# A change to a kernel

A Trainium2 kernel in raw Bass. Each change is traced through the code before it is run; then its result is given, and at the end why.

## The inputs

From the reference program:

~~~python
D_MODEL = 1024
BATCH = 1
SEQ = 256
DEPTH = 2
N_META = 16
A_HEADS = 8
A_HEAD_DIM = 64
KV_LATENT = 128
IDX_HEADS = 8
IDX_DIM = 64
TOPK_MAX = 256
Q_BLOCK = 128
R_HEADS = 4
R_QK_DIM = 64
R_V_DIM = 128
R_CHUNK = 128
ROPE_BASE = 10000.0
N_EXPERTS = 64
N_GROUPS = 8
TOP_GROUPS = 4
TOP_K = 8
D_EXPERT = 256
D_SHARED = 256
ROUTE_SCALE = 2.5
MOE_BLOCK = 128
DN_ALPHA = (2 * DEPTH) ** 0.25
DN_BETA = (8 * DEPTH) ** -0.25
EPS = 1e-6
IN_COLS = (A_HEADS * A_HEAD_DIM, KV_LATENT, IDX_HEADS * IDX_DIM, IDX_DIM, IDX_HEADS,
           R_HEADS * R_QK_DIM, R_HEADS * R_QK_DIM, R_HEADS * R_V_DIM, R_HEADS * R_V_DIM)
D_IN = sum(IN_COLS)
SPLIT_POINTS = tuple(int(v) for v in np.cumsum(IN_COLS)[:-1])
V_COL_START = SPLIT_POINTS[6]
V_COL_END = SPLIT_POINTS[7]
MIX_WIDTH = A_HEADS * A_HEAD_DIM + R_HEADS * R_V_DIM
kernel_name = "hymba_dsa_retnet_deepnorm_moe"
_drawn_inputs = setup_inputs
def setup_inputs(seed: int = 0) -> dict:
    key = jax.random.key(seed)
    ks = jax.random.split(key, 24)
    L = DEPTH
    def nrm(k, shape, scale):
        return jax.random.normal(k, shape, jnp.float32) * scale
    x = nrm(ks[0], (BATCH, SEQ, D_MODEL), 1.0)
    meta_tokens = nrm(ks[1], (N_META, D_MODEL), 1.0)
    w_in = nrm(ks[2], (L, D_MODEL, D_IN), D_MODEL ** -0.5)
    w_in = w_in.at[:, :, V_COL_START:V_COL_END].multiply(DN_BETA)
    w_uk = nrm(ks[3], (L, A_HEADS, A_HEAD_DIM, KV_LATENT), KV_LATENT ** -0.5)
    w_uv = nrm(ks[4], (L, A_HEADS, KV_LATENT, A_HEAD_DIM), KV_LATENT ** -0.5 * DN_BETA)
    kv_norm_w = 1.0 + nrm(ks[5], (L, KV_LATENT), 0.02)
    ret_norm_w = 1.0 + nrm(ks[6], (L, R_HEADS * R_V_DIM), 0.02)
    w_o = nrm(ks[7], (L, MIX_WIDTH, D_MODEL), MIX_WIDTH ** -0.5 * DN_BETA)
    ln1_g = 1.0 + nrm(ks[8], (L, D_MODEL), 0.02)
    ln1_b = nrm(ks[9], (L, D_MODEL), 0.02)
    w_router = nrm(ks[10], (L, D_MODEL, N_EXPERTS), D_MODEL ** -0.5)
    router_bias = nrm(ks[11], (L, N_EXPERTS), 0.01)
    w_gate = nrm(ks[12], (L, N_EXPERTS, D_MODEL, D_EXPERT), D_MODEL ** -0.5)
    w_up = nrm(ks[13], (L, N_EXPERTS, D_MODEL, D_EXPERT), D_MODEL ** -0.5)
    w_down = nrm(ks[14], (L, N_EXPERTS, D_EXPERT, D_MODEL), D_EXPERT ** -0.5 * DN_BETA)
    ws_gate = nrm(ks[15], (L, D_MODEL, D_SHARED), D_MODEL ** -0.5)
    ws_up = nrm(ks[16], (L, D_MODEL, D_SHARED), D_MODEL ** -0.5)
    ws_down = nrm(ks[17], (L, D_SHARED, D_MODEL), D_SHARED ** -0.5 * DN_BETA)
    ln2_g = 1.0 + nrm(ks[18], (L, D_MODEL), 0.02)
    ln2_b = nrm(ks[19], (L, D_MODEL), 0.02)
    return {"x": x, "meta_tokens": meta_tokens, "w_in": w_in, "w_uk": w_uk, "w_uv": w_uv,
            "kv_norm_w": kv_norm_w, "ret_norm_w": ret_norm_w, "w_o": w_o,
            "ln1_g": ln1_g, "ln1_b": ln1_b, "w_router": w_router, "router_bias": router_bias,
            "w_gate": w_gate, "w_up": w_up, "w_down": w_down,
            "ws_gate": ws_gate, "ws_up": ws_up, "ws_down": ws_down,
            "ln2_g": ln2_g, "ln2_b": ln2_b}
def setup_inputs(seed=0):
    import zlib
    import numpy as np
    out = dict(_drawn_inputs(seed))
    spreads = {}
    factors = {'kv_norm_w': 8.0, 'ret_norm_w': 3.068}
    for name, (base, spread) in spreads.items():
        noise = np.random.default_rng([zlib.crc32(name.encode()), seed]).standard_normal(out[name].shape)
        drawn = base * np.exp(spread * noise) if base else spread * noise
        out[name] = __import__('jax').numpy.asarray(drawn.astype(out[name].dtype))
    for name, factor in factors.items():
        out[name] = (out[name] * factor).astype(out[name].dtype)
    return out
~~~

## The kernel

This version passes the check below. Parts that the changes do not touch are left out, as marked.

~~~python
from contextlib import ExitStack
import numpy as np
import concourse.bass as bass
from concourse import mybir
F32 = mybir.dt.float32
I32 = mybir.dt.int32
ALU = mybir.AluOpType
ACT = mybir.ActivationFunctionType
AX = mybir.AxisListType.X
D = 1024
SEQ = 256
DEPTH = 2
META = 16
T = META + SEQ
# ... lines 15 to 18 left out
E, GROUPS, TOP_GROUPS = 64, 8, 4
F = 256
# ... lines 21 to 23 left out
KC = D // 128
CHUNKS = [(0, 16), (16, 128), (144, 128)]
KEYS = [16, 144, 272]
CAP = 64
# ... lines 28 to 34 stand in the diff
V, KEY, QI, QA, QK, G = range(6)
IN_COLS = [(1736, 2248), None, (640, 1152), (0, 512), (1224, 1736), (2248, 2760)]
KEY_PARTS = [(512, 640, 0), (1152, 1224, 128)]
KEY_W = 200
QUERIES = [[0, 1, 2], [1, 2]]
FIRST = [0, META]
def tally(rows):
    at, tables = 0, []
# ... lines 43 to 69 left out
NORMS = [(0, 0), (0, 1), (1, 0), (1, 1)]
NORM_ORDER = dict(TURN_ORDER)
NORM_ORDER[(1, 1)] = [1, 2]
NORM = dict(zip(NORMS, tally([NORM_ORDER[i] for i in NORMS])))
# ... lines 74 to 78 left out
OUT_BANKS = [(7,), (2, 3), (0, 1)]
SUM_BANKS = [(4,), (0, 1), (2, 3)]
EXTRA_SUMS = [EXTRA * len(row) for row in SUM_ORDER]
SCORED = [3, 5]
SHARED = tally([[1, 2] + ([0] if l == 0 else []) for l in range(DEPTH)])
# ... lines 84 to 86 left out
RET_BANK = {1: 4, 2: 5, 0: 6}
# ... lines 88 to 93 left out
JOB_BASE = [0, 17]
LATENT = [[(0, [0])] + [(g + 1, list(range(1 + 4 * g, 5 + 4 * g))) for g in range(4)],
# ... lines 96 to 102 stand in the diff
    c = {"ident": np.eye(128), "ones": np.ones((128, 128)), "alpha": ALPHA * np.eye(128)}
    half = R_QK // 2
    inv = (np.float32(10000.0) ** (-np.arange(half, dtype=np.float32) / np.float32(half))).astype(np.float32)
    cos, sin = np.zeros((128, 3, half)), np.zeros((128, 3, half))
    for n, (t0, w) in enumerate(CHUNKS):
# ... lines 108 to 114 left out
    c["decay0"] = np.concatenate([np.where(np.arange(32)[:, None] < META, f[0:32], 0.0) for f in fall], axis=0)
    c["causal"] = np.concatenate([np.where(np.arange(KEYS[n])[None, :] <= CHUNKS[n][0] + p[:, None], 0.0, NEG)
                                  for n in (1, 2)], axis=1)
# ... lines 118 to 124 stand in the diff
    with ctx:
        def sb(name, shape, dt=F32):
            return ctx.enter_context(nc.sbuf_tensor(name, shape, dt))
        def sem(name):
            return ctx.enter_context(nc.semaphore(name))
        def per_layer(name):
            return [sem(f"{name}_{l}") for l in range(DEPTH)]
        bank = [ctx.enter_context(nc.psum_tensor(f"bank{i}", [128, 512], F32)) for i in range(8)]
        ring = sb("ring", [128, 6, 4096])
        const = sb("const", [128, N_CONST])
        h_tok = sb("h_tok", [128, 3, D])
# ... lines 136 to 140 left out
        wuv = sb("wuv", [128, 8, 64])
        wr = sb("wr", [128, KC * E])
        kvn_w = sb("kvn_w", [128, LAT])
# ... lines 144 to 150 stand in the diff
        ret_stats = sb("ret_stats", [128, 12, 6])
        ret_mv = sb("ret_mv", [128, 12, 2])
        ret_var = sb("ret_var", [128, 12])
# ... lines 154 to 164 left out
        REGION = 15232
        region = sb("region", [128, REGION])
        def carve(sizes):
            at, views = 0, {}
            for name, n in sizes:
                views[name] = region[:, at:at + n]
                at += n
            assert at <= REGION, at
            return views
# ... lines 174 to 193 left out
        pT = region[:, 1088:4160].rearrange("p (g j q) -> p g j q", g=2, j=3)
        decayed = region[:, 2624:4160].rearrange("p (h n) -> p h n", h=4)
        decayed0 = region[:, 1088:1088 + T]
# ... lines 197 to 211 stand in the diff
        gates = mo["gates"].rearrange("p (c e) -> p c e", c=3)
        rows3 = {n: mo[n].rearrange("p (c e) -> p c e", c=3)
                 for n in ("score", "biased", "best2", "grp", "rank", "picked", "chosen", "tmp")}
        cube = {n: mo[n].rearrange("p (c g e) -> p c g e", c=3, g=8) for n in ("best2", "gt", "eq", "biased")}
# ... lines 216 to 223 stand in the diff
            k[name] = const[:, at:at + n]
            at += n
        decay = k["decay"].rearrange("p (h n) -> p h n", h=4)
# ... lines 227 to 233 stand in the diff
        w_in_in = [sem(f"w_in_in{s}") for s in range(6)]
        v_rest_in = sem("v_rest_in")
# ... lines 236 to 298 left out
        h_ready_tok = sem("h_ready_tok")
# ... lines 300 to 302 left out
        h_stored = sem("h_stored")
        gates_stored = sem("gates_stored")
        moe_clear = sem("moe_clear")
        rows_clear = sem("rows_clear")
# ... lines 307 to 310 left out
        chosen_ready = sem("chosen_ready")
        gates_ready = sem("gates_ready")
        chosen_turned = sem("chosen_turned")
        left_ready = sem("left_ready")
        list_step = per_layer("list_step")
        list_turned = per_layer("list_turned")
        ids_ready = per_layer("ids_ready")
        idf_ready = per_layer("idf_ready")
        count_ready = sem("count_ready")
        shared_done = sem("shared_done")
        shared_sig = sem("shared_sig")
        hid_ready = sem("hid_ready")
        hid_turned = sem("hid_turned")
# ... lines 324 to 342 stand in the diff
        out_ready = sem("out_ready")
        out_stored = sem("out_stored")
# ... lines 345 to 347 left out
        def hold_here(eng, s, value):
            eng.wait_ge(s, value)
            eng.sem_inc(passed, 1)
# ... lines 351 to 363 left out
        def meta_quads(b, cols, rows=META):
# ... lines 365 to 367 left out
        def _(sp):
# ... lines 369 to 406 left out
            sp.dma_start(h_tok[0:META, 0, :], a["meta_tokens"]).then_inc(h_in[0], 16)
# ... lines 408 to 410 left out
            for l in range(DEPTH):
                sp.wait_ge(proj_done, PROJ[l]["v0"])
                load_pair(l, 0, 0, 0, 0, True)
                sp.wait_ge(proj_done, PROJ[l]["ckv"])
                load_out(l, 0)
                sp.wait_ge(proj_done, PROJ[l]["qi3"])
                load_out(l, 1)
                sp.wait_ge(proj_done, PROJ[l]["qa3"])
                load_pair(l, 0, 0, 1, 0, True)
                sp.wait_ge(proj_done, PROJ[l]["qk0"])
                load_pair(l, 0, 0, 1, 1, True)
                sp.wait_ge(proj_done, PROJ[l][PROJ_ORDER[l][-1]])
                load_pair(l, 0, 0, 1, 2, True)
                sp.wait_ge(out_a_done, l * 4 + 4)
                sp.dma_start(wsd, wsd_v[l:l + 1].rearrange("l p j n -> (l p) j n")).then_inc(ws_down_in, 16)
                sp.wait_ge(ret_turned, RET_ALL[l])
                sp.dma_start(wsgu[:, :, 0:F], wsg_v[l:l + 1].rearrange("l p (k n) -> (l p) k n", k=KC)).then_inc(ws_gate_up_in, 16)
                sp.dma_start(wsgu[:, :, F:2 * F], wsu_v[l:l + 1].rearrange("l p (k n) -> (l p) k n", k=KC)).then_inc(ws_gate_up_in, 16)
                sp.wait_ge(w_o_half_used, l + 1)
                load_pair(l, 0, 0, 0, 1, True)
# ... lines 431 to 440 stand in the diff
                    for u in range(2):
                        for part in range(3):
                            load_pair(l, 0, i, u, part, False)
# ... lines 444 to 454 left out
            for n in (1, 2):
                sp.wait_ge(out_ready, n)
                sp.dma_start(out_v[:, n - 1, :], h_tok[:, n, :]).then_inc(out_stored, 16)
            sp.wait_ge(out_stored, 32)
        @block.tensor
        def _(pe):
            ident = k["ident"]
            mm = pe.matmul
            def turn_h(event, n):
                t0, w = CHUNKS[n]
                if event == "start":
                    pe.wait_ge(h_in[n], 16)
                    rows = h_tok[0:w, n, :].rearrange("t (p k) -> t k p", k=KC)
                else:
                    pe.wait_ge(xhat_act, NORM[event][n])
                    if n:
                        pe.wait_ge(xhat_dve, NORM_HALF[event][n])
                    rows = xhat[event[1]][0:w, n, :].rearrange("t (p k) -> t k p", k=KC)
# ... lines 473 to 477 left out
            def features_ready(event, n):
                if n:
                    pe.wait_ge(hT_act, FEATURE_ACT[event][n])
                pe.wait_ge(hT_dve, FEATURE_DVE[event][n])
            def turn_lists(l, r):
# ... lines 483 to 489 stand in the diff
                    for q, o in enumerate(meta_quads(SUM_BANKS[0][0], 256)):
                        last = mm(o, selg[:, u, 0:META], y_sb[:, u, q * 256:(q + 1) * 256], start=False, stop=stop,
                                  skip_group_check=True)
                else:
                    t0, w = CHUNKS[n]
                    last = mm(bank[SUM_BANKS[n][half]][0:w, :], selg[:, u, t0:t0 + w], y_sb[:, u, half * 512:(half + 1) * 512],
# ... lines 496 to 511 stand in the diff
                        p = i * 2 + u
# ... lines 513 to 520 stand in the diff
                            if part == 1:
                                pe.wait_ge(slot_in[base + 1], arrived)
                            w = ring[:, base + part, :].rearrange("p (e k f) -> p e k f", e=2, k=KC)
                            for kk in range(KC):
                                for e in range(2):
                                    last = mm(bank[5][64 * e:64 * e + 64, part * F:(part + 1) * F],
                                              xgT[:, u, kk, 64 * e:64 * e + 64], w[:, e, kk, :],
# ... lines 528 to 578 stand in the diff
                two_pairs(PAIRS // 2 - 1, final=True)
            def last_sums(l, r, done):
                pe.wait_ge(y_ready[l], r * 64 + 64)
                pe.wait_ge(selg_ready[l], r * 32 + 32)
                for n, half in SUM_ORDER[l]:
                    scatter(l, 1, n, half, stop=True).then_inc(done, 1)
            def close_sums(l, done, value):
                hold_here(pe, done, value)
                pe.sem_inc(scattered[l], 1)
            pe.wait_ge(ident_in, 16)
            for l in range(DEPTH):
# ... lines 590 to 770 left out
                def ret_values(n):
                    t0, w = CHUNKS[n]
                    b = bank[RET_BANK[n]]
                    if n == 0:
                        for h in range(R_HEADS):
                            rows = slice(32 * h, 32 * h + 32)
# ... lines 777 to 898 left out
                def shared_down(n, pieces):
                    t0, w = CHUNKS[n]
                    pe.wait_ge(shared_ready, SHARED[l][n])
                    for at in pieces:
                        if n == 0:
                            j, parts = at, [(o, q * 256, 256) for q, o in enumerate(meta_quads(SUM_BANKS[0][0], 256))]
                        else:
                            j, half = at // 2, at % 2
                            parts = [(bank[SUM_BANKS[n][half]][0:w, :], half * 512, 512)]
                        for o, c0, cols in parts:
                            last = mm(o, hsT[:, j, t0:t0 + w], wsd[:, j, c0:c0 + cols], start=False, stop=False,
                                      skip_group_check=True)
                    return last
                pe.wait_ge(h_ready_tok, NORM[(l, 0)][2])
# ... lines 913 to 915 left out
                if l == 0:
                    pe.wait_ge(shared_sig, SHARED[l][0])
# ... lines 918 to 925 left out
                hold_here(pe, count_ready, l + 1)
                most = pe.value_load(count_i[0:1, 0:1], min_val=0, max_val=T)
                pe.wait_ge(shared_ready, SHARED[l][QUERIES[l][0] if l == 0 else 2])
                def shared_piece(at):
                    last = shared_down(2, [at])
                    if l == 0 and at >= 2:
                        last = shared_down(0, [at - 2])
                    return last
                round_(l, 0, shared_piece)
                last_sums(l, 0, sums_done)
                with pe.If(most > CAP):
                    close_sums(l, sums_done, SUMMED[l][SUM_ORDER[l][-1]])
                    with pe.Fori(1, ROUNDS) as r:
# ... lines 939 to 944 left out
        def _(act):
            def copy(o, i, s):
                act.activation(o, i, ACT.Copy).then_inc(s, 1)
            def rows_to_features(event, n):
# ... lines 949 to 955 left out
                for kk in range(4):
                    last = act.activation(hT[:, kk, t0:t0 + w], b[:, kk * w:(kk + 1) * w], ACT.Identity,
                                          scale=ln_gT[:, ph, l, kk:kk + 1], bias=ln_bT[:, ph, l, kk:kk + 1])
                last.then_inc(hT_act, 1)
            def normalise(l, ph, n):
                act.wait_ge(ln_shift_ready, NORM[(l, ph)][n])
                w = CHUNKS[n][1]
                scale, bias = ln_rstd[0:w, n:n + 1], ln_shift[0:w, n:n + 1]
# ... lines 964 to 972 left out
            def layer_norm(l, ph, between=None):
# ... lines 974 to 983 left out
                    between()
# ... lines 985 to 994 stand in the diff
                        if not (first and u == 0):
# ... lines 996 to 1010 stand in the diff
                two_pairs(PAIRS // 2 - 1, final=True)
            rows_to_features("start", 1)
            rows_to_features("start", 2)
            for l in range(DEPTH):
# ... lines 1015 to 1066 left out
                def probs(m):
                    n, h = jobs[m]
                    at = next(j for j, (_, members) in enumerate(LATENT[l]) if m in members)
# ... lines 1070 to 1074 left out
                    first = act.activation(pT[0:16, group % 2, 0, c:c + 128], b[0:16, 0:128], ACT.Copy)
# ... lines 1076 to 1117 left out
                for n in RET_ORDER[l]:
                    t0, w = CHUNKS[n]
                    act.wait_ge(ret_turned, RET[l][n])
                    turned = bank[RET_BANK[n]][:, 0:512 if n else 128].rearrange("p (c t) -> p c t", c=4)
                    copy(qkT[:, :, t0:t0 + w], turned[:, :, 0:w], ret_mix)
                def router_rows(t0, t1, part):
                    act.wait_ge(router_sums, l * 2 + part + 1)
                    copy(mo["logitT"][0:E, t0:t1], bank[4][0:E, t0:t1], router_copied)
                def scores(ns, part):
                    act.wait_ge(router_done, l * 2 + part + 1)
                    act.wait_ge(moe_clear, l + 1)
                    for n in ns:
                        w = CHUNKS[n][1]
                        act.activation(rows3["score"][0:w, n, :], bank[7][0:w, n * E:(n + 1) * E], ACT.Sigmoid).then_inc(score_ready, 1)
                layer_norm(l, 0, lambda: router_rows(lo, 144, 0))
                scores(QUERIES[l][:-1], 0)
# ... lines 1134 to 1140 stand in the diff
                    w = CHUNKS[n][1]
                    if n:
                        act.activation(hidden[n], bank[7 - n][:, 0:F], ACT.Sigmoid).then_inc(shared_sig, 1)
# ... lines 1144 to 1147 left out
                def hidden_features(n):
                    t0, w = CHUNKS[n]
                    act.wait_ge(hid_turned, SHARED[l][n])
# ... lines 1151 to 1167 left out
        def _(dve):
# ... lines 1169 to 1197 left out
            def part_stats(l, ph, n, half):
                w = CHUNKS[n][1]
                dve.wait_ge(mix_done if ph == 0 else sums_done, (MIXED if ph == 0 else SUMMED)[l][(n, half)])
                if n == 0:
                    quads = meta_quads((OUT_BANKS if ph == 0 else SUM_BANKS)[0][0], 256)
# ... lines 1203 to 1281 left out
            def last_norm(l):
# ... lines 1283 to 1288 left out
                def scale(n):
                    dve.wait_ge(ln_rstd_ready, NORM[(l, 1)][n])
                    after_steps()
                    dve.scalar_tensor_tensor(h_tok[:, n, :], xhat[1][:, n, :], ln_rstd[:, n:n + 1], ln_par[:, 1, :],
                                             ALU.mult, ALU.add).then_inc(out_ready, 1)
# ... lines 1294 to 1299 left out
            def make_lists(l, r, j0=0, j1=CAP // 8):
                left = mo["left"][0:64, FIRST[l]:T]
                for j in range(j0, j1):
                    eight = mo["list"][0:64, 8 * j:8 * j + 8]
                    dve.max(eight, left).then_inc(list_step[l], 1)
                    hold_here(dve, list_step[l], r * (CAP // 4) + 2 * j + 1)
                    dve.match_replace(left, eight, left, 0.0).then_inc(list_step[l], 1)
                    hold_here(dve, list_step[l], r * (CAP // 4) + 2 * j + 2)
            def first_lists(l):
                left = mo["left"][0:64, FIRST[l]:T]
                for j in range(CAP // 8):
                    eight = mo["list"][0:64, 8 * j:8 * j + 8]
                    dve.max(eight, left).then_inc(list_step[l], 1)
                    dve.wait_ge(list_step[l], 2 * j + 1)
                    dve.match_replace(left, eight, left, 0.0).then_inc(list_step[l], 1)
# ... lines 1315 to 1330 stand in the diff
                    make_lists(l, r)
                read_lists(l, r)
# ... lines 1333 to 1359 stand in the diff
            step(dve.memset(ret_mv[:], 1.0))
            after_steps()
            for n in (1, 2, 0):
                rows_to_features("start", n)
            for l in range(DEPTH):
# ... lines 1365 to 1370 left out
                dve.tensor_scalar(wi[:, 1:3, :], bank[6][:, 72:216].rearrange("p (c n) -> p c n", c=2)[:, :, 64:72],
                                  I_HEADS ** -0.5, None, ALU.mult).then_inc(wi_ready, 1)
# ... lines 1373 to 1376 left out
                dve.tensor_scalar(ckv_var[:, :], ssq[:, :], 1.0 / LAT, EPS, ALU.mult, ALU.add).then_inc(ckv_var_ready, 1)
# ... lines 1378 to 1460 left out
                def ret_gate(n):
# ... lines 1462 to 1468 left out
                    dve.tensor_tensor(o, o, g_, ALU.mult).then_inc(ret_ready, 1)
# ... lines 1470 to 1478 left out
                s3 = rows3
                own_chunks = slice(QUERIES[l][0], 3)
# ... lines 1481 to 1486 stand in the diff
                after_steps()
                for n in QUERIES[l]:
# ... lines 1489 to 1494 left out
                own = part["grp"].unsqueeze(3).to_broadcast([128, nq, 8, 8])
# ... lines 1496 to 1500 left out
                step(dve.tensor_tensor(eq, eq, k["tri"].unsqueeze(1).to_broadcast([128, nq, 64]), ALU.mult))
# ... lines 1502 to 1528 left out
                def shared_hidden(n):
                    dve.wait_ge(shared_sig, SHARED[l][n])
# ... lines 1531 to 1542 left out
                dve.wait_ge(chosen_turned, l + 1)
                dve.scalar_tensor_tensor(mo["left"][0:64, lo:T], bank[4][0:64, lo:T], -1.0, k["iota_t"][0:64, lo:T],
                                         ALU.mult, ALU.mult).then_inc(left_ready, 1)
                dve.wait_ge(left_ready, l + 1)
                first_lists(l)
                step(dve.tensor_reduce(mo["cmax"][0:1, :], bank[4][0:1, 448:512], AX, ALU.max))
                after_steps()
                dve.tensor_copy(count_i[0:1, :], mo["cmax"][0:1, :]).then_inc(count_ready, 1)
                hold_here(dve, count_ready, l + 1)
                most = dve.value_load(count_i[0:1, 0:1], min_val=0, max_val=T)
# ... lines 1553 to 1562 left out
        def _(pool):
# ... lines 1564 to 1582 left out
            def rstd(l, ph, n):
                w = CHUNKS[n][1]
                pool.wait_ge(ln_var_ready, NORM[(l, ph)][n])
                pool.tensor_tensor(ln_rstd[0:w, n:n + 1], ln_var[0:w, n:n + 1], half_pow[0:w, 0:1], ALU.pow)\
                    .then_inc(ln_rstd_ready, 1)
            def finish(l, n):
                rows = slice(0, CHUNKS[n][1])
                pool.wait_ge(ln_par_in, (2 * l + 1) * 32)
                pool.wait_ge(xhat_act, NORM[(l, 0)][n])
# ... lines 1592 to 1595 left out
                pool.tensor_tensor(h_tok[rows, n, :], h_tok[rows, n, :], ln_par[rows, 1, :], ALU.add).then_inc(h_ready_tok, 1)
            def round_(l, r, between=None):
                hold_here(pool, ids_ready[l], r + 1)
# ... lines 1599 to 1612 stand in the diff
            load_mix(0)
            for ph, (g_, b_) in enumerate((("ln1_g", "ln1_b"), ("ln2_g", "ln2_b"))):
# ... lines 1615 to 1618 left out
            pool.dma_start(retn_w0[:, :], a["ret_norm_w"][0:1, :].rearrange("l (h v) -> (l h) v", h=R_HEADS)
                           .unsqueeze(1).to_broadcast([R_HEADS, 32, R_V])).then_inc(retn_w0_in, 16)
            for l in range(DEPTH):
                pool.memset(v_tok[:, 0, :], 0.0).then_inc(v_zero, 1)
                pool.wait_ge(ckv_var_ready, l + 1)
                pool.tensor_tensor(ckv_rstd[:, :], ckv_var[:, :], half_pow[:, 0:3], ALU.pow).then_inc(ckv_rstd_ready, 1)
                pool.wait_ge(const_in, 16)
                for j, n in enumerate((1, 2, 0)):
# ... lines 1627 to 1638 left out
                    pool.tensor_tensor(x[:, :, 1, :], xa[:, :, 1, :], xb[:, :, 1, :], ALU.add).then_inc(rot_ready, 1)
# ... lines 1640 to 1643 left out
                for n in RET_ORDER[l]:
                    w, cols, weight = (CHUNKS[n][1], 4 * R_V, retn_w) if n else (128, R_V, retn_w0)
                    pool.wait_ge(gate_sig, RET[l][n])
                    pool.tensor_tensor(gate[0:w, n, 0:cols], gate[0:w, n, 0:cols], sg_tmp[0:w, 0:cols], ALU.mult).then_inc(gate_mul, 1)
                    pool.wait_ge(gate_mul, RET[l][n])
                    pool.tensor_tensor(gate[0:w, n, 0:cols], gate[0:w, n, 0:cols], weight[0:w, :], ALU.mult).then_inc(gate_ready, 1)
# ... lines 1650 to 1653 left out
                pool.memset(mo["score"], 0.5).then_inc(moe_clear, 1)
                for n, then in zip(QUERIES[l], QUERIES[l][1:]):
                    finish(l, n)
                    rstd(l, 0, then)
                finish(l, 2)
# ... lines 1659 to 1669 stand in the diff
                round_(l, 0, load_next if l + 1 < DEPTH else None)
                hold_here(pool, count_ready, l + 1)
# ... lines 1672 to 1677 left out
                if l + 1 < DEPTH:
                    pool.wait_ge(h_ready_tok, NORM[(l, 1)][0])
# ... lines 1680 to 1699 left out
~~~

## The check

Each version is built for the chip and then run in the instruction-level simulator with its race detector on. The run must end, and the outputs must be finite and agree with the reference within bounds. A version can fail by a data race, a semaphore race, a deadlock, NaN or inf, wrong values, a read of memory that it has not written, or a refusal by the build. The simulator fills memory that was never written with NaN and refuses most reads of bytes that still belong to an earlier tile.

## Change 1, to the kernel above

~~~diff
--- before.py
+++ after.py
@@ -28,7 +28,9 @@
 EXTRA = 4
 ROUNDS = 1 + EXTRA
 PAIRS = E // 2
-ROW = D + E
+QUARTER = D // 4
+ROW = QUARTER + E
+XG = 4 * ROW
 FAR = 4096.0
 NEG = -1e30
 TAKEN = -3e38
@@ -96,7 +98,7 @@
           [(g + 1, list(range(4 * g, 4 * g + 4))) for g in range(4)]]
 LATENT_BASE = [0, 5]
 CONSTS = [("ident", 128), ("ones", 128), ("alpha", 128), ("cos", 96), ("sin", 96), ("decay", 4 * DEC), ("decay0", T),
-          ("causal", 144 + 272), ("causal0", 16), ("iota_t", T), ("tri", 64), ("half", 2)]
+          ("causal", 144 + 272), ("causal0", 16), ("iota_t", T), ("tri", 64), ("half", 8), ("quarter", 1)]
 N_CONST = sum(n for _, n in CONSTS)
 def shape_constants():
     p = np.arange(128)
@@ -118,7 +120,8 @@
     c["causal0"] = np.where(np.arange(16)[None, :] <= (p % 16)[:, None], 0.0, NEG)
     c["iota_t"] = np.tile(np.arange(T) - FAR, (128, 1))
     c["tri"] = np.tile((np.arange(8)[None, :] < np.arange(8)[:, None]).reshape(1, 64), (128, 1))
-    c["half"] = np.stack([p < 64, p >= 64], axis=1)
+    c["half"] = np.stack([(p // 32 == b) & (p // 64 == e) for b in range(4) for e in range(2)], axis=1)
+    c["quarter"] = (4 * FAR + p // 32)[:, None]
     return np.concatenate([np.asarray(c[n], np.float64) for n, _ in CONSTS], axis=1).astype(np.float32)
 def decoder_kernel(nc, a, out):
     ctx = ExitStack()
@@ -144,7 +147,7 @@
         retn_w = sb("retn_w", [128, R_HEADS * R_V])
         retn_w0 = sb("retn_w0", [128, R_V])
         rbias = sb("rbias", [128, E])
-        half_pow = sb("half_pow", [128, 12])
+        half_pow = sb("half_pow", [128, 4])
         ssq = sb("ssq", [128, 3])
         ckv_var = sb("ckv_var", [128, 3])
         ckv_rstd = sb("ckv_rstd", [128, 3])
@@ -197,15 +200,15 @@
         logit = mx["logit"].rearrange("p (b t) -> p b t", t=T)
         o_ret = rot
         xhat = [region[:, at:at + 3072].rearrange("p (b n) -> p b n", b=3) for at in (9143, 9192)]
-        mo = carve([("xg", 2 * ROW), ("xgT", 2 * 1024), ("y", 2 * 1024), ("selg", 2 * T), ("left", T),
+        mo = carve([("xg", 2 * XG), ("xgT", 2 * 1024), ("y", 2 * 1024), ("selg", 2 * T), ("left", T),
                     ("gates", 192), ("logitT", T), ("score", 192),
                     ("biased", 192), ("best2", 192), ("grp", 24),
                     ("gt", 192), ("eq", 192), ("rank", 24), ("picked", 192), ("chosen", 192), ("tmp", 192),
                     ("gsum", 3), ("ginv", 3), ("cmax", 1), ("sg", 256), ("ha", 256), ("h", 256), ("h2", 256),
                     ("hid0", 256)])
         mo.update({name: region[:, at:at + n] for name, at, n in
-                   (("hsT", 14536, 2 * T), ("list", 15080, CAP), ("idf", 15144, PAIRS), ("gsel", 15176, 2), ("gpair", 15178, 2))})
-        xg = mo["xg"].rearrange("p (b n) -> p b n", b=2)
+                   (("hsT", 14536, 2 * T), ("list", 15080, CAP), ("idf", 15144, PAIRS), ("gsel", 15176, 2), ("gpair", 15178, 8))})
+        xg = mo["xg"].rearrange("p (u b n) -> p u b n", u=2, b=4)
         xgT = mo["xgT"].rearrange("p (b k s) -> p b k s", b=2, k=KC)
         y_sb = mo["y"].rearrange("p (b n) -> p b n", b=2)
         selg = mo["selg"].rearrange("p (b t) -> p b t", b=2)
@@ -216,8 +219,8 @@
         hidden = [mo["hid0"], mo["selg"][:, 0:F], mo["selg"][:, F:2 * F]]
         hsT = mo["hsT"].rearrange("p (j t) -> p j t", j=2)
         wsd = mx["lat"][:, 0:2048].rearrange("p (j n) -> p j n", j=2)
-        wsgu = region[:, 2 * ROW:2 * ROW + 4096].rearrange("p (k n) -> p k n", k=KC)
-        rank_i = sb("rank_i", [128, PAIRS], I32)
+        wsgu = region[:, 2 * XG:2 * XG + 4096].rearrange("p (k n) -> p k n", k=KC)
+        rank_i = sb("rank_i", [128, 4 * PAIRS], I32)
         count_i = sb("count_i", [1, 1], I32)
         k, at = {}, 0
         for name, n in CONSTS:
@@ -227,7 +230,8 @@
         causal = {1: k["causal"][:, 0:144], 2: k["causal"][:, 144:416]}
         cos3 = k["cos"].rearrange("p (c f) -> p c f", c=3)
         sin3 = k["sin"].rearrange("p (c f) -> p c f", c=3)
-        h_rows = nc.dram_tensor("h_rows", [T, ROW], F32, kind="Internal").ap()
+        h_rows = nc.dram_tensor("h_rows", [4 * T, ROW], F32, kind="Internal").ap()
+        h_quads = h_rows.rearrange("(t q) c -> t q c", q=4)
         ident_in = sem("ident_in")
         const_in = sem("const_in")
         h_in = [sem(f"h_in{n}") for n in range(3)]
@@ -324,19 +328,16 @@
         shared_ready = sem("shared_ready")
         gates_used = per_layer("gates_used")
         gu_done = per_layer("gu_done")
-        xta_done = per_layer("xta_done")
-        xtb_done = per_layer("xtb_done")
         ht_done = per_layer("ht_done")
         y_done = per_layer("y_done")
         scattered = per_layer("scattered")
         sig_ready = per_layer("sig_ready")
-        xta_ready = per_layer("xta_ready")
         y_ready = per_layer("y_ready")
         selg_ready = per_layer("selg_ready")
         gate_read = per_layer("gate_read")
         ha_ready = per_layer("ha_ready")
         h_ready = per_layer("h_ready")
-        xtb_ready = per_layer("xtb_ready")
+        xt_ready = per_layer("xt_ready")
         ht_ready = per_layer("ht_ready")
         gathered = [per_layer(f"gathered{i}") for i in range(2)]
         gather_over = per_layer("gather_over")
@@ -431,10 +432,10 @@
                 sp.wait_ge(mix_done, MIXED[l][(2, 1)])
                 load_pair(l, 0, 0, 0, 2, True)
                 sp.wait_ge(gates_ready, l + 1)
-                if l == 0:
-                    sp.dma_start(h_rows[0:META, D:ROW], gates[0:META, 0, :]).then_inc(gates_stored, 16)
-                sp.dma_start(h_rows[META:T, D:ROW].rearrange("(c p) e -> p c e", p=128), gates[:, 1:3, :])\
-                    .then_inc(gates_stored, 16)
+                for n in QUERIES[l]:
+                    t0, w = CHUNKS[n]
+                    sp.dma_start(h_quads[t0:t0 + w, :, QUARTER:ROW], gates[0:w, n, :].unsqueeze(1).to_broadcast([w, 4, E]))\
+                        .then_inc(gates_stored, 16)
                 hold_here(sp, count_ready, l + 1)
                 most = sp.value_load(count_i[0:1, 0:1], min_val=0, max_val=T)
                 with sp.Fori(1, PAIRS // 2) as i:
@@ -483,7 +484,10 @@
                 hold_here(pe, list_step[l], r * (CAP // 4) + CAP // 4)
                 own = ident[0:64, 0:64].rearrange("p (q e) -> p e q", e=2)
                 for e in range(2):
-                    last = mm(bank[7][64 * e:64 * e + 64, 0:PAIRS], mo["list"][0:64, :], own[:, e, :], start=True, stop=True)
+                    mm(bank[7][64 * e:64 * e + 64, 0:PAIRS], mo["list"][0:64, :], own[:, e, :], start=True, stop=True)
+                for b in range(4):
+                    ranks = mo["list"][0:64, 32 * (b % 2):32 * (b % 2) + 32].unsqueeze(1).to_broadcast([64, 4, 32])
+                    last = mm(bank[7][:, PAIRS * (b + 1):PAIRS * (b + 2)], ranks, own[:, b // 2, :], start=True, stop=True)
                 last.then_inc(list_turned[l], 1)
             def scatter(l, u, n, half, stop=False):
                 if n == 0:
@@ -496,16 +500,6 @@
                               start=False, stop=stop, skip_group_check=True)
                 return last
             def round_(l, r, shared_piece=None):
-                def turn_x(u, part):
-                    rows = xg[:, u, 0:D].rearrange("s (p k) -> s k p", k=KC)
-                    for j in range(4):
-                        last = pe.transpose(bank[7][:, j * 128:(j + 1) * 128], rows[:, 4 * part + j, :], ident)
-                    last.then_inc((xta_done[l], xtb_done[l])[part], 1)
-                pe.wait_ge(gathered[0][l], r * (16 * 16) + 16)
-                pe.wait_ge(idf_ready[l], r + 1)
-                turn_x(0, 0)
-                pe.wait_ge(xta_ready[l], r * 32 + 1)
-                turn_x(0, 1)
                 def two_pairs(i, first=False, final=False):
                     for u in range(2):
                         opens, ends = first and u == 0, final and u == 1
@@ -513,8 +507,7 @@
                         base = 3 * u
                         arrived = (l * ROUNDS + r) * 256 + i * 16 + 16
                         pe.wait_ge(slot_in[base], arrived)
-                        pe.wait_ge(xtb_ready[l], r * 32 + p + 1)
-                        pe.wait_ge(xta_ready[l], r * 32 + p + 1)
+                        pe.wait_ge(xt_ready[l], r * 32 + p + 1)
                         if not opens:
                             pe.wait_ge(h_ready[l], r * 32 + p)
                         for part in range(2):
@@ -528,51 +521,34 @@
                                               start=(kk == 0), stop=(kk == KC - 1))
                             last.then_inc((gates_used[l], gu_done[l])[part], 1)
                         if not opens:
-                            pe.wait_ge(ht_ready[l], r * 32 + p)
-                        if not ends:
-                            pe.wait_ge(gathered[1 - u][l], r * (16 * 16) + ((i + u) * 16 + 16))
-                            turn_x(1 - u, 0)
-                        if not opens:
                             pe.wait_ge(y_ready[l], r * 64 + p * 2)
                             pe.wait_ge(selg_ready[l], r * 32 + p)
                             scatter(l, 1 - u, 1, 0)
-                        elif shared_piece:
-                            shared_piece(0)
-                        if not ends:
-                            pe.wait_ge(xta_ready[l], r * 32 + p + 2)
-                            turn_x(1 - u, 1)
-                        if not opens:
                             scatter(l, 1 - u, 1, 1)
-                        elif shared_piece:
-                            shared_piece(1)
-                        pe.wait_ge(h_ready[l], r * 32 + p + 1)
-                        if not ends:
-                            pe.wait_ge(xtb_ready[l], r * 32 + p + 2)
-                        for j in range(2):
-                            last = pe.transpose(bank[7][:, j * 128:(j + 1) * 128], mo["h"][:, j * 128:(j + 1) * 128], ident)
-                        last.then_inc(ht_done[l], 1)
-                        if not opens:
                             scatter(l, 1 - u, 2, 0)
                             if l == 0:
                                 scatter(l, 1 - u, 0, 0)
                         elif shared_piece:
-                            shared_piece(2)
+                            for at in range(3):
+                                shared_piece(at)
+                        pe.wait_ge(h_ready[l], r * 32 + p + 1)
+                        for j in range(2):
+                            last = pe.transpose(bank[4][:, F + j * 128:F + (j + 1) * 128], mo["h"][:, j * 128:(j + 1) * 128], ident)
+                        last.then_inc(ht_done[l], 1)
+                        if not opens:
+                            scatter(l, 1 - u, 2, 1).then_inc(scattered[l], 1)
+                        elif shared_piece:
+                            shared_piece(3).then_inc(scattered[l], 1)
                         pe.wait_ge(ht_ready[l], r * 32 + p + 1)
                         pe.wait_ge(slot_in[base + 2], arrived)
                         w = ring[:, base + 2, :].rearrange("p (e j n) -> p e j n", e=2, j=2)
                         for half in range(2):
-                            if not opens or half:
-                                pe.wait_ge(y_ready[l], r * 64 + p * 2 + half)
                             for j in range(2):
                                 for e in range(2):
-                                    last = mm(bank[6][64 * e:64 * e + 64, :],
+                                    last = mm(bank[6 + half][64 * e:64 * e + 64, :],
                                               mo["h2"][:, j * 128 + 64 * e:j * 128 + 64 * e + 64],
                                               w[:, e, j, half * 512:(half + 1) * 512], start=(j == 0), stop=(j == 1))
                             last.then_inc(y_done[l], 1)
-                            if half == 0 and not opens:
-                                scatter(l, 1 - u, 2, 1).then_inc(scattered[l], 1)
-                            elif half == 0 and shared_piece:
-                                shared_piece(3).then_inc(scattered[l], 1)
                 two_pairs(0, first=True)
                 with pe.Fori(1, PAIRS // 2 - 1) as i:
                     two_pairs(i)
@@ -985,10 +961,6 @@
                 if order[-1]:
                     rows_to_features((l, ph), order[-1])
             def round_(l, r):
-                def turned(q, u):
-                    act.wait_ge(xta_done[l], r * 32 + q + 1)
-                    act.activation(xgT[:, u, 0:4, :], bank[7][:, :].rearrange("p (k s) -> p k s", k=4), ACT.Copy)\
-                        .then_inc(xta_ready[l], 1)
                 def two_pairs(i, first=False, final=False):
                     for u in range(2):
                         p = i * 2 + u
@@ -996,15 +968,12 @@
                             act.wait_ge(ha_ready[l], r * 32 + p)
                         act.wait_ge(gu_done[l], r * 32 + p + 1)
                         act.activation(mo["sg"], bank[5][:, 0:F], ACT.Sigmoid).then_inc(sig_ready[l], 1)
-                        if not (final and u == 1):
-                            turned(p + 1, 1 - u)
                         if not (first and u == 0):
                             act.wait_ge(scattered[l], r * 32 + p)
                         for half in range(2):
                             act.wait_ge(y_done[l], r * 64 + p * 2 + half + 1)
-                            act.activation(y_sb[:, u, half * 512:(half + 1) * 512], bank[6][:, :], ACT.Copy)\
+                            act.activation(y_sb[:, u, half * 512:(half + 1) * 512], bank[6 + half][:, :], ACT.Copy)\
                                 .then_inc(y_ready[l], 1)
-                turned(0, 0)
                 two_pairs(0, first=True)
                 with act.Fori(1, PAIRS // 2 - 1) as i:
                     two_pairs(i)
@@ -1134,7 +1103,7 @@
                 router_rows(144, T, 1)
                 scores([2], 1)
                 act.wait_ge(const_in, 16)
-                act.activation(mo["xg"], const[:, 0:2 * ROW], ACT.Copy, scale=0.0).then_inc(rows_clear, 1)
+                act.activation(mo["xg"], const[:, 0:2 * XG], ACT.Copy, scale=0.0).then_inc(rows_clear, 1)
                 def shared_gate(n):
                     act.wait_ge(h_ready_tok, NORM[(l, 0)][1])
                     act.wait_ge(shared_done, SHARED[l][n])
@@ -1315,16 +1284,23 @@
                     dve.wait_ge(list_step[l], 2 * j + 2)
             def read_lists(l, r):
                 dve.wait_ge(list_turned[l], r + 1)
-                dve.tensor_scalar(rank_i[:, :], bank[7][:, 0:PAIRS], -1.0, FAR, ALU.mult, ALU.add).then_inc(ids_ready[l], 1)
+                dve.tensor_scalar(rank_i[:, :], bank[7][:, PAIRS:5 * PAIRS], -4.0, k["quarter"], ALU.mult, ALU.add).then_inc(ids_ready[l], 1)
                 dve.tensor_scalar(mo["idf"], bank[7][:, 0:PAIRS], -1.0, None, ALU.mult).then_inc(idf_ready[l], 1)
                 dve.wait_ge(idf_ready[l], r + 1)
             def round_(l, r, extra, shared_hidden=None):
                 lo = FIRST[l]
-                def turned(q, u):
-                    dve.wait_ge(xtb_done[l], r * 32 + q + 1)
-                    dve.tensor_copy(xgT[:, u, 4:8, :], bank[7][:, :].rearrange("p (k s) -> p k s", k=4)).then_inc(xtb_ready[l], 1)
+                def turned(q, u, arrived, first=False):
+                    dve.wait_ge(gathered[u][l], r * 1024 + arrived * 64)
+                    if not first:
+                        dve.wait_ge(gu_done[l], r * 32 + q - 1)
+                    for b in range(4):
+                        last = dve.transpose(xgT[:, u, :, 32 * b:32 * b + 32],
+                                             xg[:, u, b, 0:QUARTER].rearrange("s (p k) -> s k p", k=KC))
+                    last.then_inc(xt_ready[l], 1)
                 def read_gate(q, u):
-                    dve.scalar_tensor_tensor(mo["gpair"], xg[:, u, bass.ds(D + q * 2, 2)], 1.0, k["half"], ALU.mult, ALU.mult,
+                    dve.scalar_tensor_tensor(mo["gpair"].rearrange("p (b e) -> p b e", b=4),
+                                             xg[:, u, :, bass.ds(QUARTER + q * 2, 2)], 1.0,
+                                             k["half"].rearrange("p (b e) -> p b e", b=4), ALU.mult, ALU.mult,
                                              accum_out=mo["gsel"][:, u:u + 1]).then_inc(gate_read[l], 1)
                 if extra:
                     hold_here(dve, gather_over[l], r)
@@ -1333,27 +1309,34 @@
                 if shared_hidden:
                     for n in SHARED[l]:
                         shared_hidden(n)
-                turned(0, 0)
+                if shared_hidden:
+                    dve.wait_ge(hid_turned, SHARED[l][2])
+                else:
+                    dve.wait_ge(gu_done[l], r * 32)
+                turned(0, 0, 1, first=True)
                 read_gate(0, 0)
-                def two_pairs(i, final=False):
+                def two_pairs(i, first=False, final=False):
                     for u in range(2):
                         p = i * 2 + u
+                        if not (final and u == 1):
+                            turned(p + 1, 1 - u, i + u + 1, first=first and u == 0)
+                            read_gate(p + 1, 1 - u)
                         dve.wait_ge(gate_read[l], r * 32 + p + 1)
-                        dve.wait_ge(scattered[l], r * 32 + p)
+                        if not (first and u == 0):
+                            dve.wait_ge(scattered[l], r * 32 + p)
                         dve.tensor_scalar(selg[:, u, lo:T], k["iota_t"][:, lo:T], mo["idf"][:, bass.ds(p, 1)],
                                           mo["gsel"][:, u:u + 1], ALU.is_equal, ALU.mult).then_inc(selg_ready[l], 1)
                         dve.wait_ge(sig_ready[l], r * 32 + p + 1)
                         dve.tensor_tensor(mo["ha"], mo["sg"], bank[5][:, 0:F], ALU.mult).then_inc(ha_ready[l], 1)
                         dve.wait_ge(gu_done[l], r * 32 + p + 1)
-                        dve.wait_ge(ht_done[l], r * 32 + p)
+                        if not (first and u == 0):
+                            dve.wait_ge(ht_done[l], r * 32 + p)
                         dve.wait_ge(ha_ready[l], r * 32 + p + 1)
                         dve.tensor_tensor(mo["h"], mo["ha"], bank[5][:, F:2 * F], ALU.mult).then_inc(h_ready[l], 1)
-                        if not (final and u == 1):
-                            turned(p + 1, 1 - u)
-                            read_gate(p + 1, 1 - u)
                         dve.wait_ge(ht_done[l], r * 32 + p + 1)
-                        dve.tensor_copy(mo["h2"], bank[7][:, 0:F]).then_inc(ht_ready[l], 1)
-                with dve.Fori(0, PAIRS // 2 - 1) as i:
+                        dve.tensor_copy(mo["h2"], bank[4][:, F:2 * F]).then_inc(ht_ready[l], 1)
+                two_pairs(0, first=True)
+                with dve.Fori(1, PAIRS // 2 - 1) as i:
                     two_pairs(i)
                 two_pairs(PAIRS // 2 - 1, final=True)
             step(dve.memset(ssq[:], 1.0))
@@ -1481,6 +1464,7 @@
                 nq = len(QUERIES[l])
                 part = {n: s3[n][:, own_chunks, :] for n in s3}
                 cubes = {n: cube[n][:, own_chunks, :, :] for n in cube}
+                dve.wait_ge(h_ready_tok, NORM[(l, 0)][2])
                 dve.wait_ge(score_ready, SCORED[l])
                 dve.wait_ge(small_moe, l * 32 + 32)
                 step(dve.tensor_tensor(part["biased"], part["score"], rbias[:, :].unsqueeze(1).to_broadcast([128, nq, E]), ALU.add))
@@ -1599,14 +1583,16 @@
                 for q in range(PAIRS):
                     u = q % 2
                     if q >= 2:
-                        hold_here(pool, xtb_done[l], r * 32 + q - 1)
+                        hold_here(pool, xt_ready[l], r * 32 + q - 1)
                         hold_here(pool, gate_read[l], r * 32 + q - 1)
-                    pool.indirect_dma_start(out=xg[:, u, :], out_offset=None, in_=h_rows,
-                                            in_offset=bass.IndirectOffsetOnAxis(ap=rank_i[:, q:q + 1], axis=0),
-                                            bounds_check=T - 1, oob_is_err=False).then_inc(gathered[u][l], 16)
+                    for b in range(4):
+                        at = b * PAIRS + q
+                        pool.indirect_dma_start(out=xg[:, u, b, :], out_offset=None, in_=h_rows,
+                                                in_offset=bass.IndirectOffsetOnAxis(ap=rank_i[:, at:at + 1], axis=0),
+                                                bounds_check=4 * T - 1, oob_is_err=False).then_inc(gathered[u][l], 16)
                     if q == 3 and between:
                         between()
-                pool.wait_ge(gathered[1][l], r * (16 * 16) + 16 * 16)
+                pool.wait_ge(gathered[1][l], r * 1024 + 1024)
                 pool.sem_inc(gather_over[l], 1)
             pool.wait_ge(v_rest_in, 16)
             pool.dma_start(const[:, 128:N_CONST], a["consts"][:, 128:N_CONST]).then_inc(const_in, 16)
@@ -1659,11 +1645,11 @@
                 for n in QUERIES[l]:
                     t0, w = CHUNKS[n]
                     pool.wait_ge(h_ready_tok, NORM[(l, 0)][n])
-                    pool.dma_start(h_rows[t0:t0 + w, 0:D], h_tok[0:w, n, :]).then_inc(h_stored, 16)
+                    pool.dma_start(h_quads[t0:t0 + w, :, 0:QUARTER], h_tok[0:w, n, :].rearrange("t (q c) -> t q c", q=4)).then_inc(h_stored, 16)
                 load_ln(l, "ln2_g", "ln2_b")
                 pool.wait_ge(rows_clear, l + 1)
                 pool.wait_ge(h_stored, (48, 80)[l])
-                pool.wait_ge(gates_stored, (32, 48)[l])
+                pool.wait_ge(gates_stored, (48, 80)[l])
                 def load_next():
                     load_mix(l + 1)
                     load_moe(l + 1)
~~~

### Trace

**Step 1. Hunks.**
- Constants: `QUARTER`=256, `ROW`=320, `XG`=1280. `half` grows to 8 columns, and `quarter` is new.
- `half_pow` shrinks from 12 to 4 columns.
- The `mo` carve grows by 384 words. `gpair` becomes 8 wide, `xg` becomes [u, b, 320], and `wsgu` starts at 2560.
- `rank_i` becomes 128 columns. `h_rows` has 4T rows, with the view `h_quads`.
- `xta_*` and `xtb_*` are replaced by `xt_ready`.
- SP stores the gates once per chunk, four copies per row.
- PE: `turn_lists` writes bank 7 columns 0 to 159. `turn_x` is gone. `mo["h"]` is transposed into bank 4 columns 256 to 511, and y goes to banks 6 and 7.
- ACT: `turned` is gone, y is read from bank `6 + half`, and the `xg` clear is larger.
- DVE: new index arithmetic, 32×32 transposes of `xg`, moved gate reads, trip 0 peeled, and an added `h_ready_tok` wait.
- Pool: four gathers per pair, new gather totals, and new store shapes.

**Step 2. Space and aliases.** The carve runs 2560+2048+2048=6656, `selg` to 7200, `left` 7472, `gates` 7664, `logitT` 7936, `score` 8128, `picked` 9136, `chosen` 9328, `tmp` 9520, `cmax` 9527, `hid0` 10807. That is below 15232. `gpair` ends at 15186. `wsgu` covers 2560 to 6656, which is exactly `xgT` and `y`.

Does `chosen` now reach `xhat[0]`, which starts at 9143? It does. The added `dve.wait_ge(h_ready_tok, NORM[(l, 0)][2])` puts Pool's last `finish` before that chain, and the scores already depend on PE having turned `xhat`. That overlap is ordered. The `mx` carve is left out, so its overlap with words 6272 to 6656 cannot be judged.

**Step 3. Indices.** A list entry is FAR−t. The new expression gives −4(FAR−t)+4·FAR+p//32 = 4t+p//32, the row of quarter p//32. An empty slot gives at least 4·FAR=16384, above `4 * T - 1`=1087, so it is skipped.

Block b uses expert b//2 and slots 32(b%2) to 32(b%2)+31, repeated over four partition groups. Its bank 7 columns end at 160. Partition 32c+s of block b therefore holds quarter c of slot 32b+s. A DVE block transpose sends features 8(32c+p) to 8(32c+p)+7 to partition 32c+p, column 32b+s, which matches the layout read by `xgT[:, u, kk, 64 * e:64 * e + 64]`. The Trainium skill gives 32×32 blocks on VectorE. It does not describe the stepped 3-D input form.

**Step 4. Gates.** The mask `(p // 32 == b) & (p // 64 == e)` keeps a single value per partition, that of slot p. The `accum_out` sum is the right gate. Stale skipped rows have `idf`=0, while `iota_t` stays at or below −3825, so `is_equal` yields zero.

**Step 5. Gather counts.** There are 16 pairs per buffer, 4 DMAs of 16 each, giving 1024.
- Trip 0, u=0: pair 1, buffer 1, wait 64.
- Trip 0, u=1: pair 2, buffer 0, wait 128.
- Middle, i=7, u=1: pair 16, buffer 0, wait 576.
- Last, i=15, u=0: pair 31, buffer 1, wait 1024.

Pool reuses a buffer only after `xt_ready` and `gate_read` reach q−1, so no later gather into that buffer can fill a wait early. Gate stores total 48 and then 48+32=80, which matches the Pool waits.

**Step 6. Is `xgT` overwritten early?** Pair q waits for `gu_done` of q−1, meaning pair q−2 has been consumed. At the first pair of round 0, every `shared_hidden(n)` has waited on `shared_sig`, so the `wsgu` readers are finished. `hid_turned` at `SHARED[l][2]` also covers hidden 1 and 2, which lie under `selg`. In later rounds the wait is `r * 32`. No cycle appears: gu for p needs `xt_ready` p+1, which was produced one pair earlier, or before the loop for pair 0.

**Step 7. Dropped waits at the peeled trip.** In round r≥1 the first write to `selg` no longer waits for `scattered`. Pair 30's scatter and `last_sums` come before `turn_lists` on PE, and matmuls complete in program order. DVE waits for `list_turned` in `read_lists`, which closes this. The first `h` write follows the previous round's last `ht_done` wait on DVE.

**Step 8. Banks 6 and 7.** The y matmuls of pair p dropped their own `y_ready` wait. The earlier `pe.wait_ge(y_ready[l], r * 64 + p * 2)` covers both halves of pair p−1. Before trip 0, DVE has read bank 7 in `read_lists`, ahead of the `ht_ready` increment that PE awaits. Both banks are free.

**Step 9. Who else uses bank 4?** `SUM_BANKS = [(4,), ...]`: chunk 0's sum lives in bank 4 through `meta_quads(SUM_BANKS[0][0], 256)`, columns 0 to 255, with rows in each quadrant. The new transposes use columns 256 to 511. The bytes are disjoint but the bank and quadrants are the same.

Layer 0, round 0, p=0 on PE runs in this order:
1. `shared_piece(0..2)`; piece 2 also calls `shared_down(0, [0])`, writing bank 4.
2. The two transposes into bank 4, then `ht_done`=1.
3. `shared_piece(3)`, which is `shared_down(2, [3])` into bank 3 and then `shared_down(0, [1])` into bank 4.
4. Only then `pe.wait_ge(ht_ready[l], ...)`.

DVE waits for `ht_done`≥1 and runs `dve.tensor_copy(mo["h2"], bank[4][:, F:2 * F])`, reading all four quadrants of bank 4. Nothing orders that read against `shared_down(0, [1])`. The Trainium skill's PSUM page requires guarding by bank × quadrant, not by address, and disjoint columns still collide. This is an unordered TensorE write against a VectorE read. In ordinary trips `scatter(..., 0, 0)` precedes the transposes and follows the previous `ht_ready`, so only this piece is exposed.

**Step 10. Does chunk 0's sum survive the transposes?** Its matmuls all use `start=False` and rely on set bits. The transpose's flag is not printed. A transpose that opens its own group clears the bits of the whole 2 KiB bank in the written quadrants, as the PSUM page states for `first_mm`. The next matmul into chunk 0's columns, in most pairs `scatter(l, 1 - u, 0, 0)`, would then overwrite the partial sum, after each of 32 pairs. Layer 0's meta rows would keep only the last contribution and feed layer 1. That is a second fault, finite but wrong, visible only at the comparison. Layer 1 has no chunk 0 sum.

**Step 11. Weighing.** Indexing, gather counts and buffer reuse hold up. Bank 4 carries two faults. The unordered bank access occurs in layer 0's first pair, before any output exists, and no semaphore closes it. A detector working by bank should report it first. If it compares only bytes, the lost accumulation in step 10 would give wrong values instead. The forecast is a PSUM bank conflict, with wrong values as the close alternative.

Verdict before the run: it fails with a data race (chance of passing: 8 in 100).

### Result

The version was refused by the build.

~~~text
AssertionError: matmul: the stationary operand (lhsT) lowers to [[15232, 64], [0, 4], [1, 32]], which must be a [K, M] pattern with exactly one free dimension (got 3 dims including the partition dim); slice or rearrange lhsT so its free dims merge (the compiler back end: "RHS AP can only have one free dimension")
  line 1683, in kernel: decoder_kernel(nc, aps, out)
  line 460, in decoder_kernel: @block.tensor
  line 894, in _: turn_lists(l, 0)
  line 490, in turn_lists: last = mm(bank[7][:, PAIRS * (b + 1):PAIRS * (b + 2)], ranks, own[:, b // 2, :], start=True, stop=True)
~~~

## Trying a fix

The build refuses the stationary operand of the last matmul in `turn_lists`. In its pattern, 15232 is the partition step of `region` and 64 the partition count. The free part is [0, 4], the fourfold repeat from `.unsqueeze(1).to_broadcast([64, 4, 32])`, and [1, 32], the slots of block b. A step of 0 and a step of 1 cannot merge into one free dimension. The change added this operand to place the same 32 slots in all four partition groups of bank 7; `own` is the moving operand and is not named. A repair can supply the four copies with a plain 32-column stationary operand each. Writing one copy per quadrant does this without new space or another engine. The earlier two matmuls take the plain `mo["list"][0:64, :]`, and no other changed printed matmul broadcasts its stationary operand.

~~~diff
--- before.py
+++ after.py
@@ -487,6 +487,8 @@
                     mm(bank[7][64 * e:64 * e + 64, 0:PAIRS], mo["list"][0:64, :], own[:, e, :], start=True, stop=True)
                 for b in range(4):
-                    ranks = mo["list"][0:64, 32 * (b % 2):32 * (b % 2) + 32].unsqueeze(1).to_broadcast([64, 4, 32])
-                    last = mm(bank[7][:, PAIRS * (b + 1):PAIRS * (b + 2)], ranks, own[:, b // 2, :], start=True, stop=True)
+                    ranks = mo["list"][0:64, 32 * (b % 2):32 * (b % 2) + 32]
+                    for c in range(4):
+                        last = mm(bank[7][32 * c:32 * c + 32, PAIRS * (b + 1):PAIRS * (b + 2)], ranks, own[:, b // 2, :],
+                                  start=True, stop=True)
                 last.then_inc(list_turned[l], 1)
             def scatter(l, u, n, half, stop=False):
~~~

Each stationary operand now has one free dimension of 32, and 16 matmuls fill the same 128 partitions and 128 columns. Each is its own group, so a later start clears only bits, and `last` still signals the whole list. The refusal should go. It may have hidden a refusal of the stepped VectorE transpose, and steps 9 and 10 on bank 4 stand untouched, so a PSUM conflict or wrong values is the likelier outcome. Chance of passing: 7 in 100.

The patched version failed with a data race.

~~~text
RaceCondition: Single-core race (core 0)
WRITE(region) without proper synchronization with prior op WRITE(region) which is DVE instruction #292, but this WRITE is only synchronized with DVE instructions through #285.
Prior Instruction I-5035 : DVE TensorScalarPtr out=[dt.float32@region_set+15178:[[15232, 128], [1, 8]], dt.float32@region_set+15176:[[15232, 128], [1, 1]]] in=[dt.float32@region_set+256:[[15232, 128], [320, 4], [1, 2]], 1, dt.float32@const_set+3152:[[3161, 128], [1, 8]]] op0=AluOpType.mult reverse0=False op1=AluOpType.mult reverse1=False apply_transpose=False is_tensor_scalar_addr=False is_scalar_tensor_tensor=True is_tensor_tensor_scan=False negate_second_output=False  update:S[gate_read_0]++1
[cut]
~~~

### A second try, on top of the first

The first cause was right and its fault is gone; a hidden one shows. I-5035, DVE #292, is `read_gate(0, 0)`: it writes `gpair` at 15178 and `gsel` at 15176 and reads `xg` at 256. The later write is cut, but the next DVE write to `gpair` is `read_gate(1, 1)`. The change moved it ahead of the `gate_read` wait, so nothing covers #292 and DVE stands at #285. The wait must come before the next `read_gate`; here it goes ahead of `turned(p + 1, ...)` as well. Steps 9 and 10 already found the bank 4 faults, so the `h` transposes go to bank 7, which the `y_ready` wait frees and the `ht_ready` wait guards.

~~~diff
--- before.py
+++ after.py
@@ -536,5 +536,5 @@
                         pe.wait_ge(h_ready[l], r * 32 + p + 1)
                         for j in range(2):
-                            last = pe.transpose(bank[4][:, F + j * 128:F + (j + 1) * 128], mo["h"][:, j * 128:(j + 1) * 128], ident)
+                            last = pe.transpose(bank[7][:, j * 128:(j + 1) * 128], mo["h"][:, j * 128:(j + 1) * 128], ident)
                         last.then_inc(ht_done[l], 1)
                         if not opens:
@@ -1321,8 +1321,8 @@
                     for u in range(2):
                         p = i * 2 + u
+                        dve.wait_ge(gate_read[l], r * 32 + p + 1)
                         if not (final and u == 1):
                             turned(p + 1, 1 - u, i + u + 1, first=first and u == 0)
                             read_gate(p + 1, 1 - u)
-                        dve.wait_ge(gate_read[l], r * 32 + p + 1)
                         if not (first and u == 0):
                             dve.wait_ge(scattered[l], r * 32 + p)
@@ -1337,5 +1337,5 @@
                         dve.tensor_tensor(mo["h"], mo["ha"], bank[5][:, F:2 * F], ALU.mult).then_inc(h_ready[l], 1)
                         dve.wait_ge(ht_done[l], r * 32 + p + 1)
-                        dve.tensor_copy(mo["h2"], bank[4][:, F:2 * F]).then_inc(ht_ready[l], 1)
+                        dve.tensor_copy(mo["h2"], bank[7][:, 0:F]).then_inc(ht_ready[l], 1)
                 two_pairs(0, first=True)
                 with dve.Fori(1, PAIRS // 2 - 1) as i:
~~~

Before pair p+1 touches `gpair`, DVE has now waited for p+1 gate reads, all issued earlier, so no deadlock arises. Bank 7 is read out by ACT before the `h` transposes and by DVE before the new y matmuls; chunk 0's sum keeps bank 4 alone. The remaining risks are the larger carve against left-out `mx` views in layer 1, and the stepped transpose giving another layout. The repair is more likely than not to pass. Chance of passing: 60 in 100.

The patched version passed the check.

The run confirms that the earlier `gate_read` wait and the quadrant copies cure the faults the messages showed; the patched version was not run on a chip. It takes back the move of the `h` transposes to bank 4. No run tested the bank 7 hunks alone, so "already found the bank 4 faults" is proven by no run; step 10 itself rests on an unprinted flag.

## Why change 1 failed

The first rule comes from the build, as its message puts it: the stationary operand must lower to a pattern with exactly one free dimension, so its free dims have to merge. Before the change, `turn_lists` passed only `mo["list"][0:64, :]`, a single run.

The second is ordering: for compute instructions off TensorE, the check wants the second of two writes to the same bytes ordered after the first has finished, by a wait, a chain of waits or an explicit drain, even on one engine. The Trainium skill's VectorE page shows for a read after a write that program order alone is not enough. No printed line reads `gpair`, so the reported overlap there would by itself change no printed result. In the old loop the `gate_read` wait stood before the next `read_gate`. For semaphores raised by one at a time, as `gate_read` and `xt_ready` are here, a wait for at least a count is safe if every uncounted increment is ordered after it or after the counted ones.

On a chip. The build refuses this version, so no program exists and nothing reaches a chip.

The trace in hindsight. Step 3 traced the values of `ranks` and found them right, but never wrote the operand out as step and count pairs. It asked about operand form only for the DVE transpose.

Step 4 checked the mask and the sum but not that every pair writes the same `gpair`. Step 7 listed the waits dropped at the peeled trip and missed the one that the moved gate read had passed.

Step 11 ranked a race first, although a refusal by the build comes before any simulation. A race did follow once the build accepted the kernel, but on `gpair`, not on bank 4.

The unordered bank 4 read in step 9 follows from the printed waits. Step 10 rests on a transpose flag that is not printed. The patched version moved those transposes away before any run reported either, so its pass neither confirms nor refutes the two steps. The counts of steps 3 and 5 recount correctly.

To carry over. When a change gives a matmul a broadcast or rearranged stationary operand, write out its step and count pairs and check that the free dimensions merge into one. A step of 0 placed outside a run of several elements does not merge. When an instruction moves ahead of a wait, list every scratch it writes and every semaphore it raises, and check what still orders it after the previous writer and the previous increment.
